# Hybrid block of stick-breaking attention, gated linear attention and convolutional gated FFN

A Trainium2 kernel in Tile, and a series of changes to it. Each change is traced through the code, then its result is given.

The first phase normalises and transposes `x`, splits activations and weights into high and low F32R parts, and projects them on the tensor engine; the generator `gla` runs the gated linear attention between the Q, K and V projections. Intermediate results go through DRAM tiles such as `qs`, `kvs`, `gs`, `gvo` and `osc`. In the second phase `attention_steps` pairs the stick-breaking weights of one unit with the value matmuls of the unit before, and a counter `done` advances this generator between the yields of `ffn(b)` for each 512-token block. SBUF tiles rotate over the slots of their tags, PSUM is shared out as eight banks, and the recorded accesses of each tile order the engines and the DMAs. The Python order of the generators decides which write of `osc[b]` stands before which load.

## The inputs

The reference program's inputs, by name, type and shape:

~~~text
x: float32 [1, 2048, 1024]
attn_norm_g: float32 [1, 1024]
w_in: float32 [1, 1024, 3088]
w_gate_up: float32 [1, 16, 256]
b_gate_up: float32 [1, 256]
sb_out_g: float32 [1, 512]
gla_out_g: float32 [1, 512]
w_out: float32 [1, 1024, 1024]
ffn_norm_g: float32 [1, 1024]
w_ffn_up: float32 [1, 1024, 5632]
conv_w: float32 [1, 3, 5632]
conv_b: float32 [1, 5632]
w_ffn_down: float32 [1, 2816, 1024]
final_norm_g: float32 [1024]
~~~

## The kernel

This version passes the check below.

~~~python
from contextlib import ExitStack
import concourse.bass as bass
import concourse.tile as tile
from concourse import mybir
from concourse.masks import make_identity
from concourse._compat import with_exitstack
F32 = mybir.dt.float32
F32R = mybir.dt.float32r
AF = mybir.ActivationFunctionType
ALU = mybir.AluOpType
AX = mybir.AxisListType
PSUM = bass.MemoryType.PSUM
DRAM = bass.MemoryType.DRAM
P = 128
D = 1024
KT = D // P
S = 2048
NTOK = S // P
TB = 512
NB = S // TB
HD = 64
SBH = 8
SBW = 512
NPAIR = 2
C = 64
DFF = 2816
NCH = DFF // P
EPS = 1e-6
NEG = -1e30
OFF_Q, OFF_K, OFF_V, OFF_GQK, OFF_GV, OFF_LR, OFF_OG = 0, 512, 1024, 1536, 2048, 2560, 2576
GROUPS = (8, 7, 7)
@with_exitstack
def hybrid_block_kernel(ctx, tc, x, attn_norm_g, w_in, w_gate_up, b_gate_up, sb_out_g,
                        gla_out_g, w_out, ffn_norm_g, w_ffn_up, conv_w, conv_b,
                        w_ffn_down, final_norm_g, out):
    nc = tc.nc
    x = x[0]
    w_in, w_gate_up, w_out = w_in[0], w_gate_up[0], w_out[0]
    w_ffn_up, w_ffn_down = w_ffn_up[0], w_ffn_down[0]
    conv_w = conv_w[0]
    out = out[0]
    const = ctx.enter_context(tc.tile_pool(name="const", bufs=1))
    dram = ctx.enter_context(tc.tile_pool(name="dram", bufs=1, space=DRAM))
    ident = const.tile([P, P], F32, name="ident")
    make_identity(nc, ident)
    nhalf = const.tile([P, 4], F32, name="nhalf")
    nc.vector.memset(nhalf, -0.5)
    one = const.tile([P, 1], F32, name="one")
    nc.vector.memset(one, 1.0)
    bgate = const.tile([P, NPAIR], F32, name="bgate")
    nc.sync.dma_start(out=bgate, in_=b_gate_up.rearrange("o (j p) -> p (o j)", p=P))
    g_o = const.tile([P, KT], F32, name="g_o")
    nc.sync.dma_start(out=g_o[:, 0:4], in_=sb_out_g.rearrange("o (j p) -> p (o j)", p=P))
    nc.sync.dma_start(out=g_o[:, 4:8], in_=gla_out_g.rearrange("o (j p) -> p (o j)", p=P))
    dec = [const.tile([P, S // C], F32, name=f"dec{j}") for j in range(NPAIR)]
    qs = [[dram.tile([P, 2, TB], F32R, name=f"qs{h}_{b}") for b in range(NB)] for h in range(SBH)]
    kvs = [[dram.tile([P, 2, TB], F32R, name=f"kvs{h}_{b}") for b in range(NB)] for h in range(SBH)]
    gs = [[dram.tile([3, P, TB], F32, name=f"gs{j}_{b}") for b in range(NB)] for j in range(NPAIR)]
    gvo = [dram.tile([TB, 2, 512], F32, name=f"gvo{b}") for b in range(NB)]
    osc = [dram.tile([TB, D], F32, name=f"osc{b}") for b in range(NB)]
    def rstd_of(pool, ss, n, width, tag):
        ms = pool.tile([P, width], F32, tag=tag + "m", name=tag + "m")
        nc.gpsimd.tensor_scalar(out=ms, in0=ss, scalar1=1.0 / n, scalar2=EPS, op0=ALU.mult, op1=ALU.add)
        r = pool.tile([P, width], F32, tag=tag + "r", name=tag + "r")
        nc.gpsimd.tensor_tensor(out=r, in0=ms, in1=nhalf[:, :width], op=ALU.pow)
        return r
    def norm_rows(pool, src, gain, dst, tag):
        ss = pool.tile([P, 1], F32, tag=tag + "s", name=tag + "s")
        nc.scalar.activation(dst, src, AF.Square, accum_out=ss)
        r = rstd_of(pool, ss, D, 1, tag)
        nc.vector.scalar_tensor_tensor(out=dst, in0=src, scalar=r, in1=gain, op0=ALU.mult, op1=ALU.mult)
    def split_psum(hi, lo, ps, scale=None):
        if scale is None:
            nc.scalar.activation(hi, ps, AF.Copy)
            nc.vector.tensor_tensor(out=lo, in0=ps, in1=hi.bitcast(F32), op=ALU.subtract)
        else:
            nc.scalar.activation(hi, ps, AF.Identity, scale=scale)
            nc.vector.scalar_tensor_tensor(out=lo, in0=ps, scalar=scale, in1=hi.bitcast(F32),
                                           op0=ALU.mult, op1=ALU.subtract)
    def split_w(hi, lo, raw):
        nc.scalar.activation(hi, raw, AF.Copy)
        nc.gpsimd.tensor_tensor(out=lo, in0=raw, in1=hi.bitcast(F32), op=ALU.subtract)
    with ExitStack() as c1:
        hp = c1.enter_context(tc.tile_pool(name="hp", bufs=1))
        wp = c1.enter_context(tc.tile_pool(name="wp", bufs=8))
        wr = c1.enter_context(tc.tile_pool(name="wr", bufs=2))
        ev = c1.enter_context(tc.tile_pool(name="ev", bufs=2))
        pm = c1.enter_context(tc.tile_pool(name="pm", bufs=5, space=PSUM))
        pt = c1.enter_context(tc.tile_pool(name="pt", bufs=3, space=PSUM))
        hh = [hp.tile([P, KT, TB], F32R, name=f"hh{b}") for b in range(NB)]
        hl = [hp.tile([P, KT, TB], F32R, name=f"hl{b}") for b in range(NB)]
        wv = w_in.rearrange("(k p) c -> p k c", p=P)
        def load_chunk(off):
            his, los = [], []
            for k2 in range(KT // 2):
                raw = wr.tile([P, 2, 512], F32, tag="raw", name="raw")
                nc.sync.dma_start(out=raw, in_=wv[:, 2 * k2:2 * k2 + 2, off:off + 512])
                hi = wp.tile([P, 2, 512], F32R, tag="w", name="whi")
                lo = wp.tile([P, 2, 512], F32R, tag="w", name="wlo")
                split_w(hi, lo, raw)
                his += [hi[:, 0, :], hi[:, 1, :]]
                los += [lo[:, 0, :], lo[:, 1, :]]
            return his, los
        def mm_ps():
            return pm.tile([P, 512], F32, tag="mm", name="mm")
        def mm_feat(w, b, f):
            ps = mm_ps()
            whi, wlo = w
            fs = slice(f * P, (f + 1) * P)
            for k in range(KT):
                nc.tensor.matmul(ps, whi[k][:, fs], hh[b][:, k, :], start=(k == 0), stop=False)
                nc.tensor.matmul(ps, whi[k][:, fs], hl[b][:, k, :], start=False, stop=False)
                nc.tensor.matmul(ps, wlo[k][:, fs], hh[b][:, k, :], start=False, stop=(k == KT - 1))
            return ps
        def mm_tok(w, b, t):
            ps = mm_ps()
            whi, wlo = w
            ts = slice(t * P, (t + 1) * P)
            for k in range(KT):
                nc.tensor.matmul(ps, hh[b][:, k, ts], whi[k], start=(k == 0), stop=False)
                nc.tensor.matmul(ps, hh[b][:, k, ts], wlo[k], start=False, stop=False)
                nc.tensor.matmul(ps, hl[b][:, k, ts], whi[k], start=False, stop=(k == KT - 1))
            return ps
        def gv_block(w, b):
            for t in range(4):
                ps = mm_tok(w, b, t)
                gt = ev.tile([P, 512], F32, tag="gt", name="gt")
                nc.scalar.activation(gt, ps, AF.Copy)
                nc.sync.dma_start(out=gvo[b][t * P:(t + 1) * P, 0, :], in_=gt)
        with tc.tile_pool(name="xp", bufs=2) as xp, tc.tile_pool(name="sm", bufs=2) as sm:
            gat = xp.tile([P, D], F32, tag="gat", name="gat", bufs=1)
            nc.sync.dma_start(out=gat, in_=attn_norm_g.to_broadcast([P, D]))
            def prep(b):
                for t in range(4):
                    xt = xp.tile([P, D], F32, tag="xt", name="xt")
                    r0 = b * TB + t * P
                    nc.sync.dma_start(out=xt, in_=x[r0:r0 + P, :])
                    xn = xp.tile([P, D], F32, tag="xn", name="xn")
                    norm_rows(sm, xt, gat, xn, "n")
                    for k4 in range(2):
                        tp = pt.tile([P, 4, P], F32, tag="tp", name="tp")
                        for kk in range(4):
                            k = 4 * k4 + kk
                            nc.tensor.transpose(tp[:, kk, :], xn[:, k * P:(k + 1) * P], ident)
                        dh = hh[b][:, 4 * k4:4 * k4 + 4, t * P:(t + 1) * P]
                        dl = hl[b][:, 4 * k4:4 * k4 + 4, t * P:(t + 1) * P]
                        split_psum(dh, dl, tp)
            prep(0)
            w = load_chunk(OFF_GV)
            for b in range(NB):
                if b + 1 < NB:
                    prep(b + 1)
                gv_block(w, b)
        with tc.tile_pool(name="lr", bufs=2) as lp, tc.tile_pool(name="lc", bufs=1) as lc:
            lraw = lc.tile([P, KT, 16], F32, name="lraw")
            nc.sync.dma_start(out=lraw, in_=wv[:, :, OFF_LR:OFF_LR + 16])
            lw = lc.tile([P, KT, 2, 16], F32R, name="lw")
            split_w(lw[:, :, 0, :], lw[:, :, 1, :], lraw)
            gu = lc.tile([32, 256], F32, name="gu")
            nc.sync.dma_start(out=gu[0:16, :], in_=w_gate_up)
            nc.sync.dma_start(out=gu[16:32, :], in_=w_gate_up)
            mask = lc.tile([P, TB], F32, name="mask")
            nc.vector.memset(mask, 1.0)
            nc.vector.memset(mask.rearrange("p (n c) -> p n c", c=C)[:, :, 0:1], 0.0)
            w = load_chunk(OFF_GQK)
            for b in range(NB):
                pl = mm_ps()
                for k in range(KT):
                    lk = lw[:, k].rearrange("p l r -> p (l r)")
                    nc.tensor.matmul(pl[0:32, :], lk, hh[b][:, k, :], start=(k == 0), stop=False)
                    nc.tensor.matmul(pl[0:32, :], lk, hl[b][:, k, :], start=False, stop=(k == KT - 1))
                lr = lp.tile([32, TB], F32, tag="lr", name="lr", bufs=1)
                nc.scalar.activation(lr, pl[0:32, :], AF.Copy)
                for j in range(NPAIR):
                    pg = mm_ps()
                    nc.tensor.matmul(pg, gu[:, j * P:(j + 1) * P], lr, start=True, stop=True)
                    bj = bgate[:, j:j + 1]
                    e0 = lp.tile([P, TB], F32, tag="e0", name="e0")
                    nc.scalar.activation(e0, pg, AF.Abs, bias=bj)
                    nc.scalar.activation(e0, e0, AF.Exp, scale=-1.0)
                    nc.scalar.activation(e0, e0, AF.Ln, bias=one)
                    la = lp.tile([P, TB], F32, tag="la", name="la")
                    nc.vector.tensor_scalar(out=la, in0=pg, scalar1=bj, scalar2=0.0, op0=ALU.add, op1=ALU.min)
                    nc.vector.tensor_tensor(out=la, in0=la, in1=e0, op=ALU.subtract)
                    bc = lp.tile([P, TB], F32, tag="bc", name="bc")
                    nc.vector.tensor_tensor_scan(out=bc, data0=mask, data1=la, initial=0.0,
                                                 op0=ALU.mult, op1=ALU.add)
                    bcn = bc.rearrange("p (n c) -> p n c", c=C)
                    bl = la
                    nc.vector.tensor_tensor(out=bl.rearrange("p (n c) -> p n c", c=C),
                                            in0=bcn[:, :, C - 1:C].to_broadcast([P, TB // C, C]), in1=bcn,
                                            op=ALU.subtract)
                    eb = lp.tile([P, TB], F32, tag="eb", name="eb")
                    nc.scalar.activation(eb, bc, AF.Exp, scale=1.0 / 16)
                    en = e0
                    nc.scalar.activation(en, bc, AF.Exp, scale=-1.0 / 16)
                    ee = bl
                    nc.scalar.activation(ee, bl, AF.Exp, scale=1.0 / 16)
                    n0 = b * (TB // C)
                    nc.gpsimd.tensor_copy(out=dec[j][:, n0:n0 + TB // C],
                                          in_=eb.rearrange("p (n c) -> p n c", c=C)[:, :, C - 1])
                    pq = mm_feat(w, b, j)
                    nc.vector.scalar_tensor_tensor(out=eb, in0=pq, scalar=float(HD ** -0.5), in1=eb,
                                                   op0=ALU.mult, op1=ALU.mult)
                    nc.sync.dma_start(out=gs[j][b][0], in_=eb)
                    pk = mm_feat(w, b, 2 + j)
                    nc.vector.tensor_tensor(out=en, in0=pk, in1=en, op=ALU.mult)
                    nc.sync.dma_start(out=gs[j][b][1], in_=en)
                    nc.vector.tensor_tensor(out=ee, in0=pk, in1=ee, op=ALU.mult)
                    nc.sync.dma_start(out=gs[j][b][2], in_=ee)
        w = load_chunk(OFF_OG)
        for b in range(NB):
            for t in range(4):
                ps = mm_tok(w, b, t)
                gt = ev.tile([P, 512], F32, tag="gt", name="gt")
                nc.scalar.activation(gt, ps, AF.Sigmoid)
                nc.vector.tensor_tensor(out=gt, in0=ps, in1=gt, op=ALU.mult)
                nc.sync.dma_start(out=gvo[b][t * P:(t + 1) * P, 1, :], in_=gt)
        gl = c1.enter_context(tc.tile_pool(name="gl", bufs=2))
        gst = c1.enter_context(tc.tile_pool(name="gst", bufs=1))
        gmask = gst.tile([P, 2, P], F32, name="gmask")
        nc.vector.memset(gmask, 1.0)
        nc.gpsimd.affine_select(out=gmask, in_=gmask, pattern=[[0, 2], [1, P]], compare_op=ALU.is_ge,
                                fill=0.0, base=0, channel_multiplier=-1)
        nc.vector.memset(gmask[0:C, :, C:P], 0.0)
        sts = [[gst.tile([P, P], F32, name=f"S{j}_{i}") for i in range(3)] for j in range(NPAIR)]
        qbd = [gst.tile([P, 2, P], F32, name=f"qbd{i}") for i in range(3)]
        kTz = [gst.tile([P, 2, P], F32, name=f"kTz{i}") for i in range(2)]
        for zt in qbd + kTz + [sts[j][0] for j in range(NPAIR)]:
            nc.vector.memset(zt, 0.0)
        def gla():
            cnt = 0
            scur = [0, 0]
            for i in range(NB):
                for t in range(4):
                    gv = gl.tile([P, 2, 512], F32, tag="gv", name="gv")
                    nc.sync.dma_start(out=gv, in_=gvo[i][t * P:(t + 1) * P])
                    ts = slice(t * P, (t + 1) * P)
                    og = gl.tile([P, 4, P], F32, tag="og", name="og")
                    for j in range(NPAIR):
                        g3 = gl.tile([P, 2, P], F32, tag="g3", name="g3")
                        nc.sync.dma_start(out=g3, in_=gs[j][i][1:3, :, ts].rearrange("l p t -> p l t"))
                        ki, ke = g3[:, 0, :], g3[:, 1, :]
                        v2 = gv[:, 0, 2 * j * P:(2 * j + 2) * P]
                        qb = qbd[cnt % 3]
                        kT = kTz[cnt % 2]
                        cnt += 1
                        for a in range(2):
                            hs = slice(a * HD, (a + 1) * HD)
                            nc.sync.dma_start(out=qb[hs, a, :], in_=gs[j][i][0, hs, ts])
                        psa = pt.tile([P, 512], F32, tag="tp", name="psa")
                        nc.tensor.matmul(psa[:, 0:256], ki, qb.rearrange("p a q -> p (a q)"), start=True, stop=True)
                        nc.tensor.transpose(psa[:, 256:384], ke, ident)
                        am = gl.tile([P, 2, P], F32, tag="am", name="am")
                        nc.vector.tensor_tensor(out=am, in0=psa[:, 0:256].rearrange("p (a q) -> p a q", a=2),
                                                in1=gmask, op=ALU.mult)
                        for c in range(2):
                            rs = slice(c * C, (c + 1) * C)
                            nc.scalar.activation(kT[rs, c, :], psa[rs, 256:384], AF.Copy)
                        pkv = pt.tile([P, 2, 256], F32, tag="tp", name="pkv")
                        for c in range(2):
                            nc.tensor.matmul(pkv[:, c, :], kT[:, c, :], v2, start=True, stop=True)
                        s0 = sts[j][scur[j] % 3]
                        s1 = sts[j][(scur[j] + 1) % 3]
                        s2 = sts[j][(scur[j] + 2) % 3]
                        scur[j] += 2
                        n0 = i * (TB // C) + 2 * t
                        for c, (sa, sb) in enumerate(((s0, s1), (s1, s2))):
                            for a in range(2):
                                hs = slice(a * HD, (a + 1) * HD)
                                nc.vector.scalar_tensor_tensor(
                                    out=sb[hs, :], in0=sa[hs, :], scalar=dec[j][hs, n0 + c:n0 + c + 1],
                                    in1=pkv[hs, c, a * P:(a + 1) * P], op0=ALU.mult, op1=ALU.add)
                        po = pt.tile([P, 512], F32, tag="tp", name="po")
                        for a in range(2):
                            nc.tensor.matmul(po[:, a * P:(a + 1) * P], am[:, a, :], v2[:, a * P:(a + 1) * P],
                                             start=(a == 0), stop=False)
                        for c, sa in enumerate((s0, s1)):
                            for a in range(2):
                                nc.tensor.matmul(po[c * C:(c + 1) * C, a * P:(a + 1) * P],
                                                 qb[:, a, c * C:(c + 1) * C], sa, start=False, stop=(a == 1))
                        ss = gl.tile([P, 2], F32, tag="gss", name="gss")
                        jk = gl.tile([P, P], F32, tag="jk", name="jk")
                        for a in range(2):
                            nc.scalar.activation(jk, po[:, a * P:(a + 1) * P], AF.Square, accum_out=ss[:, a:a + 1])
                        r = rstd_of(gl, ss, P, 2, "gr")
                        for a in range(2):
                            f0 = (2 * j + a) * P
                            nc.vector.scalar_tensor_tensor(
                                out=og[:, 2 * j + a, :], in0=po[:, a * P:(a + 1) * P], scalar=r[:, a:a + 1],
                                in1=gv[:, 1, f0:f0 + P], op0=ALU.mult, op1=ALU.mult)
                        yield
                    nc.sync.dma_start(out=osc[i][ts, 512:1024], in_=og.rearrange("p f d -> p (f d)"))
        def qk_group(w, b, f, is_q):
            ps = mm_feat(w, b, f)
            t2 = ev.tile([P, 2, TB], F32R, tag="ev", name="qk")
            split_psum(t2[:, 0, :], t2[:, 1, :], ps)
            t2f = t2.bitcast(F32)
            for a in range(2):
                h = 2 * f + a
                src = t2f[a * HD:(a + 1) * HD]
                if is_q:
                    d0 = qs[h][b].bitcast(F32)
                    for l in range(2):
                        nc.sync.dma_start(out=d0[l * HD:(l + 1) * HD, 0, :], in_=src[:, l, :])
                        nc.sync.dma_start(out=d0[l * HD:(l + 1) * HD, 1, :], in_=src[:, 1 - l, :])
                else:
                    d0 = kvs[h][b].bitcast(F32)
                    for l in range(2):
                        nc.sync.dma_start(out=d0[l * HD:(l + 1) * HD, 0, :], in_=src[:, l, :])
        def v_group(w, b, t):
            ps = mm_tok(w, b, t)
            vt = ev.tile([P, SBH, 2, HD], F32R, tag="ev", name="vt")
            split_psum(vt[:, :, 0, :], vt[:, :, 1, :], ps.rearrange("p (h d) -> p h d", d=HD))
            vf = vt.bitcast(F32)
            for h in range(SBH):
                nc.sync.dma_start(out=kvs[h][b].bitcast(F32)[:, 1, t * P:(t + 1) * P],
                                  in_=vf[:, h].rearrange("p l d -> p (l d)"))
        gg = gla()
        n = 0
        for off in (OFF_Q, OFF_K, OFF_V):
            w = load_chunk(off)
            for b in range(NB):
                for f in range(4):
                    if off == OFF_V:
                        v_group(w, b, f)
                    else:
                        qk_group(w, b, f, off == OFF_Q)
                    n += 1
                    if n % 3:
                        next(gg, None)
        for _ in gg:
            pass
    cc = ctx.enter_context(tc.tile_pool(name="cc", bufs=1))
    xnp = ctx.enter_context(tc.tile_pool(name="xnp", bufs=1))
    wu = ctx.enter_context(tc.tile_pool(name="wu", bufs=2))
    wd = ctx.enter_context(tc.tile_pool(name="wd", bufs=3))
    gp = ctx.enter_context(tc.tile_pool(name="gp", bufs=8))
    cp = ctx.enter_context(tc.tile_pool(name="cp", bufs=2))
    sm = ctx.enter_context(tc.tile_pool(name="sm3", bufs=2))
    at = ctx.enter_context(tc.tile_pool(name="at", bufs=2))
    pc = ctx.enter_context(tc.tile_pool(name="pc", bufs=4, space=PSUM))
    pz = ctx.enter_context(tc.tile_pool(name="pz", bufs=2, space=PSUM))
    pt = ctx.enter_context(tc.tile_pool(name="ptb", bufs=1, space=PSUM))
    pa = ctx.enter_context(tc.tile_pool(name="pa", bufs=1, space=PSUM))
    mts = [cc.tile([P, TB + 1], F32, name=f"mt{i}") for i in range(2)]
    for m in mts:
        nc.vector.memset(m[:, TB:TB + 1], 1.0)
    identr = cc.tile([P, P], F32R, name="identr")
    nc.vector.tensor_copy(out=identr, in_=ident)
    mb0 = xnp.tile([P, P], F32, tag="xn", name="mb0")
    nc.vector.memset(mb0, 0.0)
    nc.gpsimd.affine_select(out=mb0, in_=mb0, pattern=[[-1, P]], compare_op=ALU.is_gt,
                            fill=NEG, base=0, channel_multiplier=1)
    mbias = cc.tile([P, P], F32R, name="mbias")
    nc.vector.tensor_copy(out=mbias, in_=mb0)
    gf = cc.tile([P, D], F32, name="gf")
    nc.sync.dma_start(out=gf, in_=ffn_norm_g.to_broadcast([P, D]))
    cw = cc.tile([P, 3, 2 * NCH], F32, name="cw")
    for k in range(3):
        nc.sync.dma_start(out=cw[:, k, :], in_=conv_w[k].rearrange("(n p) -> p n", p=P),
                          allow_slow_non_contiguous=True)
    cb = cc.tile([P, 2 * NCH], F32, name="cb")
    nc.sync.dma_start(out=cb, in_=conv_b.rearrange("o (n p) -> p (o n)", p=P), allow_slow_non_contiguous=True)
    halo = [cc.tile([P, 2 * NCH, 2], F32, name=f"halo{i}") for i in range(2)]
    hadd = cc.tile([P, 2 * NCH, 2], F32, name="hadd")
    htmp = cc.tile([P, 2 * NCH], F32, name="htmp")
    h2h = cc.tile([P, KT, TB], F32R, name="h2h")
    h2l = cc.tile([P, KT, TB], F32R, name="h2l")
    wuv = w_ffn_up.rearrange("(k p) (s c) -> p s k c", p=P, s=2)
    mcount = [0]
    def attention(i, h):
        qt = at.tile([P, 2, TB], F32R, tag="q", name="qt", bufs=1)
        nc.gpsimd.dma_start(out=qt, in_=qs[h][i])
        prev = [None] * 4
        state = {"acc": None, "late": None}
        def weights(c):
            kt = at.tile([P, 2, TB], F32R, tag="kv", name="kt", bufs=3)
            nc.gpsimd.dma_start(out=kt, in_=kvs[h][c])
            wts = []
            for t in range(4):
                diag = c == i
                width = (t + 1) * P if diag else TB
                z = pz.tile([P, TB], F32, tag="z", name="z")
                for l in range(2):
                    nc.tensor.matmul(z[:, :width], qt[:, l, t * P:(t + 1) * P], kt[:, 0, :width],
                                     start=(l == 0), stop=(l == 1 and not diag))
                if diag:
                    nc.tensor.matmul(z[:, width - P:width], identr, mbias, start=False, stop=True)
                m = mts[mcount[0] % 2]
                mcount[0] += 1
                lo = TB - width
                nc.scalar.activation(m[:, lo:TB], z[:, :width], AF.Sigmoid, scale=-0.125)
                wt = at.tile([P, TB], F32, tag="wt", name="wt", bufs=8)
                nc.scalar.activation(wt[:, :width], z[:, :width], AF.Sigmoid, scale=0.125)
                pp = at.tile([P, TB + 1], F32, tag="pp", name="pp")
                init = 1.0 if prev[t] is None else prev[t]
                mr = m[:, lo:TB + 1][:, ::-1]
                nc.vector.tensor_tensor_scan(out=pp[:, lo:TB + 1][:, ::-1], data0=mr, data1=mr, initial=init,
                                             op0=ALU.mult, op1=ALU.bypass)
                if c > 0:
                    cy = at.tile([P, 1], F32, tag=f"cy{t}", name="cy")
                    nc.vector.tensor_copy(out=cy, in_=pp[:, lo:lo + 1])
                    prev[t] = cy
                eng = nc.gpsimd if t == 1 else nc.vector
                eng.tensor_tensor(out=wt[:, :width], in0=wt[:, :width], in1=pp[:, lo + 1:TB + 1], op=ALU.mult)
                wts.append(wt)
                yield None
            yield kt, wts
        def values(c, kt, wts):
            if state["acc"] is None:
                state["acc"] = pa.tile([P, TB], F32, tag="acc", name="acc")
            acc = state["acc"]
            def weigh(kb, cs, wh, wl):
                v = kt[:, 1, kb * P:(kb + 1) * P]
                nc.tensor.matmul(acc[:, cs], v, wh[:, cs], start=(c == i and kb == 0), stop=False)
                nc.tensor.matmul(acc[:, cs], v, wl[:, cs], start=False, stop=(c == 0 and kb == 3))
            for kb in range(4):
                j = kb if c == i else 0
                cs = slice(j * P, TB)
                tp = pt.tile([P, 4, P], F32, tag="tp", name="tp")
                for t in range(j, 4):
                    nc.tensor.transpose(tp[:, t, :], wts[t][:, kb * P:(kb + 1) * P], ident)
                tpf = tp.rearrange("p t q -> p (t q)")[:, cs]
                wh = at.tile([P, TB], F32R, tag="wh", name="wh")
                wl = at.tile([P, TB], F32R, tag="wl", name="wl")
                split_psum(wh[:, cs], wl[:, cs], tpf)
                if state["late"]:
                    state["late"]()
                state["late"] = lambda kb=kb, cs=cs, wh=wh, wl=wl: weigh(kb, cs, wh, wl)
                yield
            if c == 0:
                state["late"]()
                finish(acc)
        def finish(acc):
            asb = at.tile([P, TB], F32, tag="wt", name="asb", bufs=8)
            nc.scalar.activation(asb, acc, AF.Copy)
            tp = pt.tile([P, 4, P], F32, tag="tp", name="tp")
            for t in range(4):
                nc.tensor.transpose(tp[:, t, :], asb[:, t * P:(t + 1) * P], ident)
            oh = at.tile([P, 4, HD], F32, tag="oh", name="oh")
            nc.scalar.activation(oh, tp[:, :, HD:P], AF.Copy)
            nc.vector.tensor_tensor(out=oh, in0=tp[:, :, 0:HD], in1=oh, op=ALU.add)
            sq = at.tile([P, 4, HD], F32, tag="sq", name="sq", bufs=1)
            nc.gpsimd.tensor_tensor(out=sq, in0=oh, in1=oh, op=ALU.mult)
            ss = at.tile([P, 4], F32, tag="ss", name="ss")
            nc.vector.tensor_reduce(out=ss, in_=sq, axis=AX.X, op=ALU.add)
            r = rstd_of(at, ss, HD, 4, "sb")
            nc.vector.tensor_tensor(out=oh, in0=oh, in1=r.rearrange("p (t o) -> p t o", o=1).to_broadcast([P, 4, HD]),
                                    op=ALU.mult)
            nc.sync.dma_start(out=osc[i][:, h * HD:(h + 1) * HD].rearrange("(t p) d -> p t d", p=P), in_=oh)
        return weights, values
    def attention_steps(blocks):
        units = []
        for i in blocks:
            for h in range(SBH):
                units += [(i, h, c) for c in range(i, -1, -1)]
        ready = None
        fns = None
        for (i, h, c) in units:
            if c == i:
                fns = attention(i, h)
            wg = fns[0](c)
            vg = ready[0](*ready[1:]) if ready else iter(())
            for t in range(4):
                next(wg)
                next(vg, None)
                yield
            for _ in vg:
                pass
            kt, wts = next(wg)
            ready = (fns[1], c, kt, wts)
        for _ in ready[0](*ready[1:]):
            yield
    def accumulate(lhs, w_rows, x1):
        G = len(lhs)
        for n in range(2):
            ns = slice(n * 512, (n + 1) * 512)
            accs = [pc.tile([P, 512], F32, tag="c", name=f"d{t}") for t in range(4)]
            for ci in range(G):
                raw = wd.tile([P, 512], F32, tag="draw", name="draw", bufs=2)
                nc.sync.dma_start(out=raw, in_=w_rows[ci * P:(ci + 1) * P, ns])
                whi = wd.tile([P, 512], F32R, tag="dhi", name="dhi")
                wlo = wd.tile([P, 512], F32R, tag="dlo", name="dlo")
                split_w(whi, wlo, raw)
                gh, gw = lhs[ci]
                for t in range(4):
                    ts = slice(t * P, (t + 1) * P)
                    nc.tensor.matmul(accs[t], gh[:, ts], whi, start=(ci == 0), stop=False)
                    nc.tensor.matmul(accs[t], gh[:, ts], wlo, start=False, stop=False)
                    nc.tensor.matmul(accs[t], gw[:, ts], whi, start=False, stop=(ci == G - 1))
                yield 2.6
            for t in range(4):
                nc.vector.tensor_tensor(out=x1[:, t, ns], in0=accs[t], in1=x1[:, t, ns], op=ALU.add)
    def ffn(b):
        x1 = cc.tile([P, 4, D], F32, tag="x1", name="x1")
        nc.sync.dma_start(out=x1, in_=x[b * TB:(b + 1) * TB, :].rearrange("(t p) d -> p t d", p=P))
        def o_feat(f):
            ot = xnp.tile([P, 4, P], F32, tag="ot", name="ot", bufs=2)
            nc.sync.dma_start(out=ot, in_=osc[b][:, f * P:(f + 1) * P].rearrange("(t p) d -> p t d", p=P))
            tp = pc.tile([P, 4, P], F32, tag="c", name="tpo")
            for t in range(4):
                nc.tensor.transpose(tp[:, t, :], ot[:, t, :], ident)
            hi = gp.tile([P, TB], F32R, tag="gh", name="ohi")
            lo = gp.tile([P, TB], F32R, tag="gw", name="olo")
            split_psum(hi, lo, tp.rearrange("p t q -> p (t q)"), scale=g_o[:, f:f + 1])
            return hi, lo
        yield from accumulate([o_feat(f) for f in range(KT)], w_out, x1)
        for t in range(4):
            xn = xnp.tile([P, D], F32, tag="xn", name="xn2")
            norm_rows(sm, x1[:, t, :], gf, xn, "f")
            for k4 in range(2):
                tp = pc.tile([P, 4, P], F32, tag="c", name="tpu")
                for kk in range(4):
                    k = 4 * k4 + kk
                    nc.tensor.transpose(tp[:, kk, :], xn[:, k * P:(k + 1) * P], ident)
                ks4 = slice(4 * k4, 4 * k4 + 4)
                ts = slice(t * P, (t + 1) * P)
                split_psum(h2h[:, ks4, ts], h2l[:, ks4, ts], tp)
            yield 0.9
        hcur, hprev = halo[b % 2], halo[(b + 1) % 2]
        if b > 0:
            nc.vector.tensor_tensor(out=hadd[:, :, 0], in0=hprev[:, :, 0], in1=cw[:, 0, :], op=ALU.mult)
            nc.vector.tensor_tensor(out=htmp, in0=hprev[:, :, 1], in1=cw[:, 1, :], op=ALU.mult)
            nc.vector.tensor_tensor(out=hadd[:, :, 0], in0=hadd[:, :, 0], in1=htmp, op=ALU.add)
            nc.vector.tensor_tensor(out=hadd[:, :, 1], in0=hprev[:, :, 1], in1=cw[:, 0, :], op=ALU.mult)
        ch0 = 0
        for G in GROUPS:
            gts = []
            for c in range(ch0, ch0 + G):
                cs = []
                for s in range(2):
                    raw = wu.tile([P, KT, P], F32, tag="uraw", name="uraw")
                    nc.sync.dma_start(out=raw, in_=wuv[:, s, :, c * P:(c + 1) * P])
                    whi = wu.tile([P, KT, P], F32R, tag="uhi", name="uhi", bufs=3)
                    wlo = wu.tile([P, KT, P], F32R, tag="ulo", name="ulo", bufs=3)
                    split_w(whi, wlo, raw)
                    ps = pc.tile([P, TB], F32, tag="c", name="ups")
                    for k in range(KT):
                        nc.tensor.matmul(ps, whi[:, k, :], h2h[:, k, :], start=(k == 0), stop=False)
                        nc.tensor.matmul(ps, whi[:, k, :], h2l[:, k, :], start=False, stop=False)
                        nc.tensor.matmul(ps, wlo[:, k, :], h2h[:, k, :], start=False, stop=(k == KT - 1))
                        if k == KT // 2 - 1:
                            yield 2.6
                    n = s * NCH + c
                    ct = cp.tile([P, TB], F32, tag=f"c{s}", name="ct")
                    nc.scalar.activation(ct, ps, AF.Identity, bias=cb[:, n:n + 1], scale=cw[:, 2, n:n + 1])
                    if b + 1 < NB:
                        nc.scalar.activation(hcur[:, n, :], ps[:, TB - 2:TB], AF.Copy)
                    if b > 0:
                        nc.gpsimd.tensor_tensor(out=ct[:, 0:2], in0=ct[:, 0:2], in1=hadd[:, n, :], op=ALU.add)
                    nc.vector.scalar_tensor_tensor(out=ct[:, 1:TB], in0=ps[:, 0:TB - 1], scalar=cw[:, 1, n:n + 1],
                                                   in1=ct[:, 1:TB], op0=ALU.mult, op1=ALU.add)
                    nc.vector.scalar_tensor_tensor(out=ct[:, 2:TB], in0=ps[:, 0:TB - 2], scalar=cw[:, 0, n:n + 1],
                                                   in1=ct[:, 2:TB], op0=ALU.mult, op1=ALU.add)
                    cs.append(ct)
                    yield 2.6
                ca, cv = cs
                sg = cp.tile([P, TB], F32, tag="sg", name="sg")
                nc.scalar.activation(sg, ca, AF.Sigmoid)
                nc.vector.tensor_tensor(out=sg, in0=sg, in1=ca, op=ALU.mult)
                nc.vector.tensor_tensor(out=sg, in0=sg, in1=cv, op=ALU.mult)
                gh = gp.tile([P, TB], F32R, tag="gh", name="gh")
                gw = gp.tile([P, TB], F32R, tag="gw", name="gw")
                nc.scalar.activation(gh, sg, AF.Copy)
                nc.vector.tensor_tensor(out=gw, in0=sg, in1=gh.bitcast(F32), op=ALU.subtract)
                gts.append((gh, gw))
            yield from accumulate(gts, w_ffn_down[ch0 * P:(ch0 + G) * P, :], x1)
            ch0 += G
        gfin = wu.tile([P, D], F32, tag="uraw", name="gfin")
        nc.sync.dma_start(out=gfin, in_=final_norm_g.rearrange("(o d) -> o d", o=1).to_broadcast([P, D]))
        for t in range(4):
            yt = xnp.tile([P, D], F32, tag="xn", name="yt")
            norm_rows(sm, x1[:, t, :], gfin, yt, "f")
            r0 = b * TB + t * P
            nc.sync.dma_start(out=out[r0:r0 + P, :], in_=yt)
    for _ in attention_steps([0]):
        pass
    later = attention_steps([1, 2, 3])
    total_steps = 4 * SBH * (2 + 3 + 4)
    need = [0, 4 * SBH * 2 + 5, 4 * SBH * 5 + 5, total_steps + 5]
    done = 0
    span = 3 * 383.0
    clock = 0.0
    for b in range(NB):
        while done < need[b]:
            if next(later, "end") == "end":
                done = 10 ** 9
            done += 1
        for dt in ffn(b):
            clock += dt
            while done < total_steps + 5 and done < clock / span * (total_steps + 5):
                if next(later, "end") == "end":
                    done = 10 ** 9
                done += 1
_INS = ["x", "attn_norm_g", "w_in", "w_gate_up", "b_gate_up", "sb_out_g", "gla_out_g", "w_out",
        "ffn_norm_g", "w_ffn_up", "conv_w", "conv_b", "w_ffn_down", "final_norm_g"]
_OUTS = [((1, S, D), "float32")]
def kernel(**inputs):
    import numpy as _np
    import concourse.bacc as _bacc
    import concourse.tile as _tile
    from concourse import mybir as _mybir
    from concourse.bass_utils import run_bass_kernel_spmd as _run
    nc = _bacc.Bacc("TRN2", target_bir_lowering=False, num_devices=1)
    arrays, args = {}, []
    for name in _INS:
        a = _np.ascontiguousarray(inputs[name])
        arrays[f"in_{name}_dram"] = a
        args.append(nc.dram_tensor(f"in_{name}_dram", a.shape, _mybir.dt.from_np(a.dtype), kind="ExternalInput").ap())
    for i, (shape, dtype) in enumerate(_OUTS):
        dt = _mybir.dt.from_np(_np.dtype(dtype))
        args.append(nc.dram_tensor(f"out_{i}_dram", shape, dt, kind="ExternalOutput").ap())
    with _tile.TileContext(nc) as tc:
        hybrid_block_kernel(tc, *args)
    r = _run(nc, [arrays], core_ids=[0])
    return r.results[0]["out_0_dram"]
~~~

## The check

Each version is built for the chip and then run in the instruction-level simulator with its race detector on. The run must end, and the outputs must be finite and agree with the reference within bounds. A version can fail by a data race (a PSUM bank conflict among them), a semaphore race, a deadlock, NaN or inf, wrong values, a read of memory that it has not written, or a refusal by the build. The simulator fills memory that was never written with NaN and refuses most reads of bytes that still belong to an earlier tile. Tile gives a tile its slot at its first write; tiles of one tag take their slots in the order in which the code first writes them, while other ready work may be reordered; a deadlock over slots is found when the kernel is built.

## Change 1, to the kernel above

~~~diff
--- before.py
+++ after.py
@@ -348,7 +348,7 @@
         nc.vector.memset(m[:, TB:TB + 1], 1.0)
     identr = cc.tile([P, P], F32R, name="identr")
     nc.vector.tensor_copy(out=identr, in_=ident)
-    mb0 = xnp.tile([P, P], F32, tag="xn", name="mb0")
+    mb0 = cc.tile([P, P], F32, name="mb0")
     nc.vector.memset(mb0, 0.0)
     nc.gpsimd.affine_select(out=mb0, in_=mb0, pattern=[[-1, P]], compare_op=ALU.is_gt,
                             fill=NEG, base=0, channel_multiplier=1)
@@ -373,7 +373,7 @@
         qt = at.tile([P, 2, TB], F32R, tag="q", name="qt", bufs=1)
         nc.gpsimd.dma_start(out=qt, in_=qs[h][i])
         prev = [None] * 4
-        state = {"acc": None, "late": None}
+        state = {"acc": None}
         def weights(c):
             kt = at.tile([P, 2, TB], F32R, tag="kv", name="kt", bufs=3)
             nc.gpsimd.dma_start(out=kt, in_=kvs[h][c])
@@ -411,10 +411,6 @@
             if state["acc"] is None:
                 state["acc"] = pa.tile([P, TB], F32, tag="acc", name="acc")
             acc = state["acc"]
-            def weigh(kb, cs, wh, wl):
-                v = kt[:, 1, kb * P:(kb + 1) * P]
-                nc.tensor.matmul(acc[:, cs], v, wh[:, cs], start=(c == i and kb == 0), stop=False)
-                nc.tensor.matmul(acc[:, cs], v, wl[:, cs], start=False, stop=(c == 0 and kb == 3))
             for kb in range(4):
                 j = kb if c == i else 0
                 cs = slice(j * P, TB)
@@ -425,12 +421,12 @@
                 wh = at.tile([P, TB], F32R, tag="wh", name="wh")
                 wl = at.tile([P, TB], F32R, tag="wl", name="wl")
                 split_psum(wh[:, cs], wl[:, cs], tpf)
-                if state["late"]:
-                    state["late"]()
-                state["late"] = lambda kb=kb, cs=cs, wh=wh, wl=wl: weigh(kb, cs, wh, wl)
+                last = c == 0 and kb == 3
+                v = kt[:, 1, kb * P:(kb + 1) * P]
+                nc.tensor.matmul(acc[:, cs], v, wh[:, cs], start=(c == i and kb == 0), stop=False)
+                nc.tensor.matmul(acc[:, cs], v, wl[:, cs], start=False, stop=last)
                 yield
             if c == 0:
-                state["late"]()
                 finish(acc)
         def finish(acc):
             asb = at.tile([P, TB], F32, tag="wt", name="asb", bufs=8)
@@ -478,7 +474,7 @@
             ns = slice(n * 512, (n + 1) * 512)
             accs = [pc.tile([P, 512], F32, tag="c", name=f"d{t}") for t in range(4)]
             for ci in range(G):
-                raw = wd.tile([P, 512], F32, tag="draw", name="draw", bufs=2)
+                raw = wd.tile([P, 512], F32, tag="draw", name="draw")
                 nc.sync.dma_start(out=raw, in_=w_rows[ci * P:(ci + 1) * P, ns])
                 whi = wd.tile([P, 512], F32R, tag="dhi", name="dhi")
                 wlo = wd.tile([P, 512], F32R, tag="dlo", name="dlo")
@@ -567,7 +563,7 @@
                 gts.append((gh, gw))
             yield from accumulate(gts, w_ffn_down[ch0 * P:(ch0 + G) * P, :], x1)
             ch0 += G
-        gfin = wu.tile([P, D], F32, tag="uraw", name="gfin")
+        gfin = xnp.tile([P, D], F32, tag="gfin", name="gfin")
         nc.sync.dma_start(out=gfin, in_=final_norm_g.rearrange("(o d) -> o d", o=1).to_broadcast([P, D]))
         for t in range(4):
             yt = xnp.tile([P, D], F32, tag="xn", name="yt")
@@ -578,7 +574,7 @@
         pass
     later = attention_steps([1, 2, 3])
     total_steps = 4 * SBH * (2 + 3 + 4)
-    need = [0, 4 * SBH * 2 + 5, 4 * SBH * 5 + 5, total_steps + 5]
+    need = [0, 4 * SBH * 2 + 4, 4 * SBH * 5 + 4, total_steps + 4]
     done = 0
     span = 3 * 383.0
     clock = 0.0
@@ -589,7 +585,7 @@
             done += 1
         for dt in ffn(b):
             clock += dt
-            while done < total_steps + 5 and done < clock / span * (total_steps + 5):
+            while done < total_steps + 4 and done < clock / span * (total_steps + 4):
                 if next(later, "end") == "end":
                     done = 10 ** 9
                 done += 1
~~~

The change issues each value matmul pair directly instead of deferring it through `state["late"]`, gives `mb0` and `gfin` slots of their own, raises `draw` to three buffers, and lowers the step counts from `+ 5` to `+ 4`. Two things are to be checked: whether the SBUF pools still fit, and whether `finish` has written every head's part of `osc[b]` before `ffn(b)` loads it.

`cc` holds 59.5 KiB per partition: `h2h`, `h2l` and `x1` take 16 each, the smaller tiles 11 with padding to 32 bytes, and `mb0` 0.5. `xnp` holds `xn`, two `ot` buffers and `gfin`, 12 in all. `wu` takes 32, `wd` 18 with three `draw` buffers, `gp` 32, `cp` 12, `const` 0.875 and `sm3` 0.1875, a sum of 166.5625. The Trainium skill's page "SBUF — State Buffer" leaves 224 − 16 = 208 KiB, so at most 41.4375 remain. `at` needs 16 for `wt`, 12 for `kv`, 4 for `q`, 8 for `wh` and `wl`, 3 for `oh` and `sq`, and 4.5 for `pp`, `cy` and the statistics: 47.5. It has no room.

`values` calls `finish` on its fifth `next`, so block 3's last `finish` belongs to call 288 + 5 = 293 of `later`. Both `need[3]` and the loop bound now end at 292, and head 7's columns of `osc[3]` stay unwritten when `ffn(3)` loads them. This second fault needs a run; the build stops at the pool first.

Verdict: the build refuses it.

Result: the version was refused by the build.

~~~text
ValueError: Not enough space for pool "at" with 47.5 kb per partition, max_allocated=0 in MemoryType.SB. There was 41.28125 kb per partition left
  Pool allocated at kernel.py:341
  line 611, in kernel: hybrid_block_kernel(tc, *args)
~~~

## Change 2, to the kernel above

~~~diff
--- before.py
+++ after.py
@@ -348,7 +348,7 @@
         nc.vector.memset(m[:, TB:TB + 1], 1.0)
     identr = cc.tile([P, P], F32R, name="identr")
     nc.vector.tensor_copy(out=identr, in_=ident)
-    mb0 = xnp.tile([P, P], F32, tag="xn", name="mb0")
+    mb0 = cc.tile([P, P], F32, name="mb0")
     nc.vector.memset(mb0, 0.0)
     nc.gpsimd.affine_select(out=mb0, in_=mb0, pattern=[[-1, P]], compare_op=ALU.is_gt,
                             fill=NEG, base=0, channel_multiplier=1)
@@ -373,7 +373,7 @@
         qt = at.tile([P, 2, TB], F32R, tag="q", name="qt", bufs=1)
         nc.gpsimd.dma_start(out=qt, in_=qs[h][i])
         prev = [None] * 4
-        state = {"acc": None, "late": None}
+        state = {"acc": None}
         def weights(c):
             kt = at.tile([P, 2, TB], F32R, tag="kv", name="kt", bufs=3)
             nc.gpsimd.dma_start(out=kt, in_=kvs[h][c])
@@ -411,10 +411,6 @@
             if state["acc"] is None:
                 state["acc"] = pa.tile([P, TB], F32, tag="acc", name="acc")
             acc = state["acc"]
-            def weigh(kb, cs, wh, wl):
-                v = kt[:, 1, kb * P:(kb + 1) * P]
-                nc.tensor.matmul(acc[:, cs], v, wh[:, cs], start=(c == i and kb == 0), stop=False)
-                nc.tensor.matmul(acc[:, cs], v, wl[:, cs], start=False, stop=(c == 0 and kb == 3))
             for kb in range(4):
                 j = kb if c == i else 0
                 cs = slice(j * P, TB)
@@ -425,12 +421,12 @@
                 wh = at.tile([P, TB], F32R, tag="wh", name="wh")
                 wl = at.tile([P, TB], F32R, tag="wl", name="wl")
                 split_psum(wh[:, cs], wl[:, cs], tpf)
-                if state["late"]:
-                    state["late"]()
-                state["late"] = lambda kb=kb, cs=cs, wh=wh, wl=wl: weigh(kb, cs, wh, wl)
+                last = c == 0 and kb == 3
+                v = kt[:, 1, kb * P:(kb + 1) * P]
+                nc.tensor.matmul(acc[:, cs], v, wh[:, cs], start=(c == i and kb == 0), stop=False)
+                nc.tensor.matmul(acc[:, cs], v, wl[:, cs], start=False, stop=last)
                 yield
             if c == 0:
-                state["late"]()
                 finish(acc)
         def finish(acc):
             asb = at.tile([P, TB], F32, tag="wt", name="asb", bufs=8)
@@ -567,7 +563,7 @@
                 gts.append((gh, gw))
             yield from accumulate(gts, w_ffn_down[ch0 * P:(ch0 + G) * P, :], x1)
             ch0 += G
-        gfin = wu.tile([P, D], F32, tag="uraw", name="gfin")
+        gfin = xnp.tile([P, D], F32, tag="gfin", name="gfin")
         nc.sync.dma_start(out=gfin, in_=final_norm_g.rearrange("(o d) -> o d", o=1).to_broadcast([P, D]))
         for t in range(4):
             yt = xnp.tile([P, D], F32, tag="xn", name="yt")
@@ -578,7 +574,7 @@
         pass
     later = attention_steps([1, 2, 3])
     total_steps = 4 * SBH * (2 + 3 + 4)
-    need = [0, 4 * SBH * 2 + 5, 4 * SBH * 5 + 5, total_steps + 5]
+    need = [0, 4 * SBH * 2 + 4, 4 * SBH * 5 + 4, total_steps + 4]
     done = 0
     span = 3 * 383.0
     clock = 0.0
@@ -589,7 +585,7 @@
             done += 1
         for dt in ffn(b):
             clock += dt
-            while done < total_steps + 5 and done < clock / span * (total_steps + 5):
+            while done < total_steps + 4 and done < clock / span * (total_steps + 4):
                 if next(later, "end") == "end":
                     done = 10 ** 9
                 done += 1
~~~

The change issues the value matmuls directly after `split_psum` instead of through `state["late"]`, moves `mb0` and `gfin` to separate slots, and lowers the step counts in `need` and the interleaving loop from `+ 5` to `+ 4`. Two things are to be checked: whether `later` advances through each block's last `finish` before `ffn(b)` reads `osc[b]`, and whether `cc` and `xnp` fit in SBUF.

`values` yields four times and calls `finish` on the fifth `next`, so block 1 needs call 69 of `later`, block 2 call 165 and block 3 call 293. One `ffn` adds 388.4 to `clock`; with `span` 1149 and 292 steps, `done` is 99 after `ffn(0)` and 198 after `ffn(1)`, enough for blocks 1 and 2. For block 3 both `need[3]` and the loop bound end at 292. Head 7 never writes columns 448:512 of `osc[3]`, which `o_feat(3)` loads, and the simulator holds NaN there.

Before any of this runs, the pools must be placed. `const` takes 0.875 KiB per partition, `cc` 59 + 0.5 for `mb0`, `xnp` 8 + 4 for `gfin`, `wu` 32, `wd` 16, `gp` 32, `cp` 12 and `sm3` 0.1875, together 164.5625. A partition's 224 KiB less 16 KiB of DMA descriptor scratch is 208, which leaves at most 43.4375. `at` asks for 43 in `wt`, `kv`, `q`, `wh`, `wl`, `oh` and `sq` and 4.5 for `pp`, `cy` and the statistics, 47.5 in all. The build stops at that pool.

Verdict: the build refuses it.

Result: the version was refused by the build.

~~~text
ValueError: Not enough space for pool "at" with 47.5 kb per partition, max_allocated=0 in MemoryType.SB. There was 43.28125 kb per partition left
  Pool allocated at kernel.py:341
  line 611, in kernel: hybrid_block_kernel(tc, *args)
~~~

## Change 3, to the kernel above

~~~diff
--- before.py
+++ after.py
@@ -373,7 +373,7 @@
         qt = at.tile([P, 2, TB], F32R, tag="q", name="qt", bufs=1)
         nc.gpsimd.dma_start(out=qt, in_=qs[h][i])
         prev = [None] * 4
-        state = {"acc": None, "late": None}
+        state = {"acc": None}
         def weights(c):
             kt = at.tile([P, 2, TB], F32R, tag="kv", name="kt", bufs=3)
             nc.gpsimd.dma_start(out=kt, in_=kvs[h][c])
@@ -411,10 +411,6 @@
             if state["acc"] is None:
                 state["acc"] = pa.tile([P, TB], F32, tag="acc", name="acc")
             acc = state["acc"]
-            def weigh(kb, cs, wh, wl):
-                v = kt[:, 1, kb * P:(kb + 1) * P]
-                nc.tensor.matmul(acc[:, cs], v, wh[:, cs], start=(c == i and kb == 0), stop=False)
-                nc.tensor.matmul(acc[:, cs], v, wl[:, cs], start=False, stop=(c == 0 and kb == 3))
             for kb in range(4):
                 j = kb if c == i else 0
                 cs = slice(j * P, TB)
@@ -425,12 +421,12 @@
                 wh = at.tile([P, TB], F32R, tag="wh", name="wh")
                 wl = at.tile([P, TB], F32R, tag="wl", name="wl")
                 split_psum(wh[:, cs], wl[:, cs], tpf)
-                if state["late"]:
-                    state["late"]()
-                state["late"] = lambda kb=kb, cs=cs, wh=wh, wl=wl: weigh(kb, cs, wh, wl)
+                last = c == 0 and kb == 3
+                v = kt[:, 1, kb * P:(kb + 1) * P]
+                nc.tensor.matmul(acc[:, cs], v, wh[:, cs], start=(c == i and kb == 0), stop=False)
+                nc.tensor.matmul(acc[:, cs], v, wl[:, cs], start=False, stop=last)
                 yield
             if c == 0:
-                state["late"]()
                 finish(acc)
         def finish(acc):
             asb = at.tile([P, TB], F32, tag="wt", name="asb", bufs=8)
@@ -470,8 +466,11 @@
                 pass
             kt, wts = next(wg)
             ready = (fns[1], c, kt, wts)
+            if ready_marks is not None:
+                ready_marks.append((i, h, c))
         for _ in ready[0](*ready[1:]):
             yield
+    ready_marks = None
     def accumulate(lhs, w_rows, x1):
         G = len(lhs)
         for n in range(2):
~~~

The change issues each pair of value matmuls right after its `split_psum` instead of one step later through `state["late"]`, and adds a `ready_marks` test to `attention_steps`. Two things are to be checked: whether `acc` receives every product once, with its first and last matmul flagged, before `finish` reads it, and whether `ready_marks` is bound when the `attention_steps` generator first reads it.

For one head of block `i`, `values` runs for `c` from `i` down to 0 with four `kb` each, and every pass issues one matmul with `wh` and one with `wl`, 8(i + 1) in all. The first has `start=True` and, as `j` is 0, `cs` covers columns 0:512, so it clears the bank's written bits and writes every column. All others have `start=False` and add. In the diagonal unit `cs` begins at `kb * P`, because earlier query tiles take no weight from that key block. `last` is true once, for `c == 0` and `kb == 3`, and `finish(acc)` stands after that loop. No deferred call remains, so each product enters once before the copy into `asb`. The `yield` per `kb` is kept, so `finish` still falls on the fifth `next`, which `+ 5` counts.

`ready_marks = None` stands in the kernel body after the `def` and before `for _ in attention_steps([0])`. A generator body starts at its first `next`, and nothing inside assigns the name. The test reads None, and `append` is never reached.

Verdict: it passes the check.

Result: the version passed the check.

## Change 4, on top of change 3

~~~diff
--- before.py
+++ after.py
@@ -238,7 +238,7 @@
                     ts = slice(t * P, (t + 1) * P)
                     og = gl.tile([P, 4, P], F32, tag="og", name="og")
                     for j in range(NPAIR):
-                        g3 = gl.tile([P, 2, P], F32, tag="g3", name="g3")
+                        g3 = gl.tile([P, 2, P], F32, tag="g3", name="g3", bufs=3)
                         nc.sync.dma_start(out=g3, in_=gs[j][i][1:3, :, ts].rearrange("l p t -> p l t"))
                         ki, ke = g3[:, 0, :], g3[:, 1, :]
                         v2 = gv[:, 0, 2 * j * P:(2 * j + 2) * P]
@@ -466,11 +466,8 @@
                 pass
             kt, wts = next(wg)
             ready = (fns[1], c, kt, wts)
-            if ready_marks is not None:
-                ready_marks.append((i, h, c))
         for _ in ready[0](*ready[1:]):
             yield
-    ready_marks = None
     def accumulate(lhs, w_rows, x1):
         G = len(lhs)
         for n in range(2):
~~~

The change gives the `g3` tag three buffers instead of the pool's two and removes the `ready_marks` test and assignment from the attention code. Two things are to be checked: whether the pools open together with `gl` and `gst` fit in SBUF, and whether each `g3` slot is reloaded only after the matmul on `ki` and the transpose of `ke` have read it.

When `gst` is opened, `xp`, `sm`, `lp` and `lc` have left their `with` blocks, while `const`, `hp`, `wp`, `wr`, `ev` and `gl` are still open. `hp` takes 128 KiB per partition for four `hh` and four `hl` tiles of 16, `wp` 32, `wr` 8, `ev` 12 and `const` 0.875. In `gl`, `gv` takes 8, `og` 4, `am` 2, `jk` 1, the statistics 0.1875, and `g3` 3 at three buffers of 1, so 18.1875. The sum is 199.0625. The Trainium skill's page "SBUF — State Buffer" gives 224 − 16 = 208 KiB, and at most 8.9375 remain. `gst` needs 1 for `gmask`, 3 for six `sts` tiles, 3 for `qbd` and 2 for `kTz`, which is 9. The pool is at least 64 bytes short, and the build cannot place it.

The fourth `g3` tile takes the first one's slot, and a slot is released only after every recorded accessor, here the load, the matmul on `ki` and the transpose of `ke`. That order holds, but the kernel does not get as far as running it.

Verdict: the build refuses it.

Result: the version was refused by the build.

~~~text
ValueError: Not enough space for pool "gst" with 9 kb per partition, max_allocated=0 in MemoryType.SB. There was 8.78125 kb per partition left
  Pool allocated at kernel.py:220
  line 611, in kernel: hybrid_block_kernel(tc, *args)
~~~
